# A change to a kernel

A Trainium2 kernel in raw Bass. Each change is traced through the code before it is run; then its result is given, and at the end why.

## The inputs

From the reference program:

~~~python
D_MODEL = 1024
BATCH = 1
SEQ = 512
DEPTH = 1
DEC_BATCH = 8
DEC_SEQ = 1
PAST_LEN = 4096
PAGE_SIZE = 128
D_MIX = D_MODEL
D_REC = D_MIX // 2
D_CONV = D_MIX - D_REC
REC_HEADS = 8
REC_HEAD_DIM = D_REC // REC_HEADS
REC_CONV_W = 4
RG_C = 8.0
CONF_CONV_W = 31
N_MEM = 256
XA_HEADS = 4
XA_HEAD_DIM = D_MODEL // XA_HEADS
N_EXPERTS = 64
TOP_K = 8
N_GROUPS = 8
TOPK_GROUPS = 4
D_EXPERT = D_MODEL // 4
D_SHARED = D_EXPERT
ROUTED_SCALE = 2.5
EXPERT_BLOCK = 128
LN_EPS = 1e-5
ALPHA = (2 * DEPTH) ** 0.25
BETA = (8 * DEPTH) ** -0.25
kernel_name = 'hymba_griffin_conformer_moe_decoder_step'
~~~

The reference program's inputs, by name, type and shape:

~~~text
x_prompt: float32 [1, 512, 1024]
x_sample: float32 [8, 1, 1024]
mem_prompt: float32 [1, 256, 1024]
state_rglru_h: float32 [1, 8, 512]
state_rglru_conv: float32 [1, 8, 3, 512]
state_dwconv: float32 [1, 8, 30, 512]
cache_mem_k: float32 [1, 8, 256, 4, 256]
cache_mem_v: float32 [1, 8, 256, 4, 256]
w_in: float32 [1, 1024, 2048]
b_in: float32 [1, 2048]
w_conv_a: float32 [1, 4, 512]
b_conv_a: float32 [1, 512]
w_rg_a: float32 [1, 8, 64, 64]
b_rg_a: float32 [1, 512]
w_rg_x: float32 [1, 8, 64, 64]
b_rg_x: float32 [1, 512]
rg_lambda: float32 [1, 512]
w_conv_b: float32 [1, 31, 512]
b_conv_b: float32 [1, 512]
ln_c_g: float32 [1, 512]
ln_c_b: float32 [1, 512]
w_out: float32 [1, 1024, 1024]
ln1_g: float32 [1, 1024]
ln1_b: float32 [1, 1024]
w_q: float32 [1, 1024, 1024]
w_k: float32 [1, 1024, 1024]
w_v: float32 [1, 1024, 1024]
w_o: float32 [1, 1024, 1024]
ln2_g: float32 [1, 1024]
ln2_b: float32 [1, 1024]
w_router: float32 [1, 1024, 64]
router_bias: float32 [1, 64]
w1_e: float32 [1, 64, 1024, 256]
w3_e: float32 [1, 64, 1024, 256]
w2_e: float32 [1, 64, 256, 1024]
w1_s: float32 [1, 1024, 256]
w3_s: float32 [1, 1024, 256]
w2_s: float32 [1, 256, 1024]
ln3_g: float32 [1, 1024]
ln3_b: float32 [1, 1024]
~~~

## The kernel

This version passes the check below. Parts that the changes do not touch are left out, as marked.

~~~python
from contextlib import ExitStack
import math
import concourse.bass as bass
from concourse import mybir
ALU = mybir.AluOpType
ACT = mybir.ActivationFunctionType
AX = mybir.AxisListType
F32 = mybir.dt.float32
I32 = mybir.dt.int32
U32 = mybir.dt.uint32
BF16 = mybir.dt.bfloat16
P = 128
D = 1024
KC = D // P
SEQ, NS = 512, 8
T = SEQ + NS
HALF = T // 2
RC = 4
TT = 5
N_MEM, XH, XD = 256, 4, 256
E, FE, TOPK = 64, 256, 8
WA, WB = 4, 31
# ... lines 23 to 27 left out
NROW = T * TOPK
FAR = 8192.0
LCAP = 64
ROUNDS = (T + CAP - LCAP + CAP - 1) // CAP
# ... lines 32 to 34 left out
PAR_SPEC = [("b_in", 16), ("w_conv_a", 16), ("b_conv_a", 4), ("b_rg_a", 4), ("b_rg_x", 4), ("rg_lambda", 4),
            ("b_conv_b", 4), ("ln_c_g", 4), ("ln_c_b", 4), ("ln1_g", 8), ("ln1_b", 8), ("ln2_g", 8), ("ln2_b", 8)]
PAR_AT = {}
_row = 0
for _n, _k in PAR_SPEC:
# ... lines 40 to 46 stand in the diff
GROUPS += [(f"ra{c}", "A") for c in range(RC)] + [(f"ri{c}", "A") for c in range(RC)]
GROUPS += [("k0", "A"), ("cmean", "V"), ("k1", "A"), ("cvar", "A"), ("kt0", "A"), ("kt1", "A"), ("hlast", "V")]
GROUPS += [(f"wo{c}", "V") for c in range(KC)] + [("mean1", "V"), ("v1a", "A"), ("var1", "A"), ("v1b", "A")]
GROUPS += [(f"q{c}", "A") for c in range(KC)] + [("qs", "A")]
ATTENTION = ["sc0", "sc1", "sc2", "pt0", "sc3", "pt1", "pt2", "pt3", "o0", "o1", "o2", "o3", "o4", "o5", "o6", "o7",
             "xa0", "xa1", "ssT", "xa2", "spT", "xa3"]
GROUPS += [(name, "V" if name[0] == "x" else "A") for name in ATTENTION]
GROUPS += [(f"xa{c}", "V") for c in range(4, KC)]
GROUPS += [("mean2a", "V"), ("var2a", "A"), ("os", "A"), ("osT", "A")]
GROUPS += [(f"xb{c}", "V") for c in range(KC)]
GROUPS += [("h1a0", "A"), ("mean2b", "V"), ("h3a0", "V"), ("var2b", "A"), ("h1b0", "A"), ("rt0", "A"),
           ("rt1", "A"), ("x20", "A"), ("rtT", "A"), ("x21", "A"), ("x22", "A")]
GROUPS += [("h3b0", "V"), ("h1a1", "A"), ("h3a1", "V"), ("h1b1", "A"), ("key", "V"), ("h3b1", "V"), ("beaten", "V"),
           ("swT", "A"), ("x23", "A"), ("sorted", "V"), ("order", "V"), ("x24", "A"), ("rank", "V"), ("count", "V")]
GROUPS += [(f"so{t}", "V") for t in range(TT)]
# ... lines 62 to 72 stand in the diff
def is_light(n):
    return n % NB in LIGHT
def lights(k):
    return len(LIGHT) * (k // NB) + sum(1 for l in LIGHT if l <= k % NB)
# ... lines 77 to 82 left out
def width(t):
    return P if t < TT - 1 else NS
def decoder_step(nc: bass.Bass, ins, outs):
    I = ins
    (o_yp, o_ys, o_hp, o_cap, o_cbp, o_mk, o_mv, o_hs, o_cas, o_cbs) = outs
    with ExitStack() as ctx:
        def sb(name, shape, dt=F32):
            return ctx.enter_context(nc.sbuf_tensor(name, shape, dt))
        def sem(name):
            return ctx.enter_context(nc.semaphore(name))
        x2_rows = nc.dram_tensor("x2_rows", [T, D], F32)
        q_rows = nc.dram_tensor("q_rows", [NS, D], F32)
        y_rows = nc.dram_tensor("y_rows", [NROW, D], F32)
        arena = sb("arena", [P, 3 * 8192])
        act_mem = sb("act_mem", [P, A_SIZE])
        kv_mem = sb("kv_mem", [P, 4096])
        mk_mem = sb("mk_mem", [P, 2048])
        ident = sb("ident", [P, P])
# ... lines 101 to 103 left out
        par = sb("par", [P, NPAR])
# ... lines 105 to 111 left out
        small = sb("small", [P, 44])
        order = sb("order", [1, E], I32)
        psum = ctx.enter_context(nc.psum_tensor("psum", [P, 4, D], F32))
# ... lines 115 to 120 left out
        xT = rows(A0, KC)
# ... lines 122 to 125 left out
        x_tok = act_mem[:, A3:A3 + TT * D].rearrange("p (t n) -> p t n", t=TT)
        raw_par = act_mem[0:P, A1:A1 + P]
        raw_wcb = act_mem[0:P, A1 + P:A1 + 2 * P]
# ... lines 129 to 152 left out
        sp = mk_mem[0:32, 1344:1600]
# ... lines 154 to 157 left out
        base = act_mem[:, A1:A1 + TT * D].rearrange("p (t n) -> p t n", t=TT)
# ... lines 159 to 180 left out
        idx_y = sb("idx_y", [P, NB], U32)
        idx_x = sb("idx_x", [P, NB], U32)
        over = sb("over", [P, 1], I32)
        ln3g, ln3b = kv_mem[:, 0:1024], kv_mem[:, 1024:2048]
        R = [kv_mem[:, 2048 + 320 * n:2368 + 320 * n].rearrange("p (t e) -> p t e", t=TT) for n in range(6)]
        score_t = kv_mem[0:E, 0:T]
# ... lines 187 to 203 left out
        slots_r = gate_w[:, 0, 2, 0:CAP]
        slots2 = gate_w[:, 0, 3, :]
        sw = kv_mem[:, 3328:3968].rearrange("p (t n) -> p t n", t=TT)
        wr = gate_w[:, 1, :, :].rearrange("p c n -> p (c n)").rearrange("p (k e) -> p k e", k=KC)
# ... lines 208 to 214 stand in the diff
            return wcb[:, c:(WB - 1) * RC:RC].unsqueeze(1).broadcast_to([P, NS, WB - 1])
        def value_cache(b):
            return cache(0, b) if b < 4 else cache(2, b - 4)
        def wslot(n):
            return arena[:, 8192 * n:8192 * n + 8192].rearrange("p (k n) -> p k n", k=KC)
        def cache(n, b):
            return arena[:, 8192 * n + 2048 * b:8192 * n + 2048 * b + 2048].rearrange("p (m n) -> p m n", m=2)
        def ew(n):
            at = 6144 * n
            return (arena[:, at:at + 4096].rearrange("p (w k n) -> p w k n", w=2, k=KC),
                    arena[:, at + 4096:at + 6144].rearrange("p (k n) -> p k n", k=2))
        q_all = arena[:, 0:NS * D].rearrange("p (b n) -> p b n", b=NS)
        w1s = arena[:, 16384:18432].rearrange("p (k n) -> p k n", k=KC)
        w3s = arena[:, 18432:20480].rearrange("p (k n) -> p k n", k=KC)
        w2s = arena[:, 20480:22528].rearrange("p (k n) -> p k n", k=2)
        s_full = sem("s_full")
        s_emA = sem("s_emA")
        s_emV = sem("s_emV")
        s_par = sem("s_par")
# ... lines 234 to 244 stand in the diff
        s_stateout = sem("s_stateout")
        s_kout = sem("s_kout")
        s_const = sem("s_const")
        s_gwz = sem("s_gwz")
        s_late = sem("s_late")
        s_v = sem("s_v")
# ... lines 251 to 278 left out
        s_val = [sem(f"s_val{n}") for n in range(NS // 2)]
# ... lines 280 to 287 left out
        s_sw = sem("s_sw")
        s_perm = sem("s_perm")
        s_selp = sem("s_selp")
# ... lines 291 to 297 stand in the diff
        m_ip = sem("m_ip")
        m_idx = sem("m_idx")
        m_iv = sem("m_iv")
# ... lines 301 to 311 left out
        m_yv = sem("m_yv")
        m_s = [sem(f"m_s{n}") for n in range(2)]
        m_z = sem("m_z")
# ... lines 315 to 322 stand in the diff
        s_sd = sem("s_sd")
        s_var = sem("s_var")
        s_res = sem("s_res")
        def emptied(eng, g):
            who = GROUPS[g][1]
            n = sum(1 for _, w in GROUPS[:g + 1] if w == who)
            eng.wait_ge(s_emA if who == "A" else s_emV, n)
        def wait_out(eng, name):
            emptied(eng, GID[name])
        def wait_full(eng, name):
            eng.wait_ge(s_full, GID[name] + 1)
        def bank(name):
            return psum[:, PAIR.get(name, GID[name] % 4), :]
        def two(ap):
            return ap.rearrange("p (h n) -> p h n", h=2)[:, :, 0:HALF]
        def load_parameters(eng, spec, s):
            for name, k in spec:
                a = I[name][0]
                src = a.rearrange("j (c p) -> (j c) p", p=P) if name == "w_conv_a" else a.rearrange("(c p) -> c p", p=P)
                eng.dma_start(raw_par[PAR_AT[name]:PAR_AT[name] + k, :], src).then_inc(s, 16)
        block = ctx.enter_context(nc.Block())
# ... lines 344 to 354 stand in the diff
                sp.dma_start(wslot(slot), src.rearrange("(k p) n -> p k n", p=P)).then_inc(s_load[n], 16)
            def big_cache(n, slot, src, b0):
                for b in range(4):
                    sp.dma_start(cache(slot, b), src[0, b0 + b].rearrange("(p m) h d -> p m (h d)", m=2)).then_inc(
                        s_load[n], 16)
            big(2, 2, I["w_v"][0])
            wait_out(sp, "cb")
            sp.dma_start(mem_tok, I["mem_prompt"][0].rearrange("(m p) n -> p m n", p=P)).then_inc(s_mem, 16)
            wait_full(sp, "zs3")
            big(3, 0, I["w_k"][0])
            wait_full(sp, "zg3")
            big(4, 1, I["w_out"][0])
# ... lines 367 to 369 left out
            sp.dma_start(wr, I["w_router"][0].rearrange("(k p) e -> p k e", p=P)).then_inc(s_wr, 16)
# ... lines 371 to 376 left out
            big(5, 0, I["w_q"][0])
# ... lines 378 to 393 left out
            for b in range(NS):
                sp.dma_start(q_all[:, b, :], q_rows[b:b + 1, :].broadcast_to([P, D])).then_inc(s_qall[b // 2], 16)
            def values(b):
                sp.dma_start(value_cache(b), I["cache_mem_v"][0, b].rearrange("(p m) h d -> p m (h d)", m=2)).then_inc(
# ... lines 398 to 402 left out
            for n in range(4):
                sp.dma_start(wslot(1)[:, :, 256 * n:256 * n + 256], w_o[:, :, 256 * n:256 * n + 256]).then_inc(s_wo[n], 16)
# ... lines 405 to 407 left out
            sp.wait_ge(s_ss, NS)
# ... lines 409 to 411 left out
            sp.dma_start(w1s, I["w1_s"][0].rearrange("(k p) n -> p k n", p=P)).then_inc(s_load[8], 16)
            sp.dma_start(w3s, I["w3_s"][0].rearrange("(k p) n -> p k n", p=P)).then_inc(s_load[8], 16)
            sp.dma_start(w2s, I["w2_s"][0].rearrange("(k p) n -> p k n", p=P)).then_inc(s_load[8], 16)
            def expert(n, e, s):
                wu, wd = ew(n)
                sp.dma_start(wu[:, 0], I["w1_e"][0, e].rearrange("(p k) n -> p k n", k=KC)).then_inc(s, 16)
                sp.dma_start(wu[:, 1], I["w3_e"][0, e].rearrange("(p k) n -> p k n", k=KC)).then_inc(s, 16)
                sp.dma_start(wd, I["w2_e"][0, e].rearrange("(k p) n -> p k n", p=P)).then_inc(s, 16)
# ... lines 420 to 423 left out
            sp.dma_start(ln3g, I["ln3_g"][0].rearrange("(a n) -> a n", a=1).broadcast_to([P, D])).then_inc(s_lnw, 16)
            sp.dma_start(ln3b, I["ln3_b"][0].rearrange("(a n) -> a n", a=1).broadcast_to([P, D])).then_inc(s_lnw, 16)
# ... lines 426 to 438 left out
            n_max = sp.value_load(over[0:1, 0:1], min_val=0, max_val=T + CAP)
# ... lines 440 to 443 left out
            for p in range(2):
                sp.wait_ge(m_s[p], 16 * (E // 2))
            sp.wait_ge(s_done, 1)
# ... lines 447 to 457 stand in the diff
            sp.wait_ge(s_stateout, 16 * 2)
            sp.wait_ge(s_kout, 16 * 2)
        @block.gpsimd
        def _(gp):
            load_parameters(gp, PAR_SPEC[8:], s_par2)
            gp.memset(ident[:, :], 0.0).then_inc(s_const, 1)
            gp.dma_start(st_h, I["state_rglru_h"][0]).then_inc(s_state, 16)
            gp.dma_start(st_ca, I["state_rglru_conv"][0].rearrange("b j n -> (b j) n")).then_inc(s_state, 16)
            for r in range(2):
                gp.dma_start(st_cb[:, r, :], I["state_dwconv"][0, 4 * r:4 * r + 4].rearrange("b j n -> (b j) n")).then_inc(s_state, 16)
            gp.wait_ge(s_const, 1)
            gp.affine_select(out=ident[:, :], in_=ident[:, :], compare_op=ALU.not_equal, fill=1.0, base=0,
                             pattern=[[-1, P]], channel_multiplier=1).then_inc(s_const, 1)
            gp.memset(mean_d[:, :], 1.0 / D).then_inc(s_const, 1)
# ... lines 472 to 477 stand in the diff
                for q in range(2):
                    gp.dma_start(gate_w[64 * q:64 * q + 64, m, :, 64 * q:64 * q + 64],
                                 I[name][0].rearrange("(c q) i j -> q i c j", q=2)[q]).then_inc(s_gw, 16)
            gp.dma_start(o_cas[0, :, 0:WA - 2, :], I["state_rglru_conv"][0, :, 1:WA - 1, :]).then_inc(s_stateout, 16)
            gp.dma_start(o_cbs[0, :, 0:WB - 2, :], I["state_dwconv"][0, :, 1:WB - 1, :]).then_inc(s_stateout, 16)
            wait_out(gp, "cb")
            for c in range(RC):
                gp.tensor_tensor(cprod_b[:, c], cbT[:, c, :].rearrange("p (b j) -> p b j", b=NS), wb_row(c),
                                 ALU.mult).then_inc(s_convp, 1)
            gp.wait_ge(s_glu, RC)
            for c in range(RC):
                gp.tensor_scalar(cT[:, c, SEQ:T], gluT[:, c, SEQ:T], wb_tap(c, WB - 1), col("b_conv_b", c),
# ... lines 490 to 492 left out
            gp.iota(slots, pattern=[[1, CAP]], base=0, channel_multiplier=0, allow_small_or_imprecise_dtypes=True).then_inc(s_late, 1)
            gp.wait_ge(s_late, 2)
            gp.affine_select(out=tri, in_=tri, compare_op=ALU.is_gt, fill=0.0, base=0, pattern=[[1, P]],
                             channel_multiplier=-1).then_inc(s_late, 1)
# ... lines 497 to 501 left out
            gp.iota(row8, pattern=[[0, TT]], base=0, channel_multiplier=TOPK,
                    allow_small_or_imprecise_dtypes=True).then_inc(s_late, 1)
            gp.iota(tile8, pattern=[[TOPK * P, TT]], base=-int(FAR), channel_multiplier=0,
                    allow_small_or_imprecise_dtypes=True).then_inc(s_late, 1)
            gp.wait_ge(s_late, 7)
            gp.affine_select(out=rmask[:, 4:5], in_=rmask[:, 4:5], compare_op=ALU.is_gt, fill=0.0, base=NS,
                             pattern=[[0, 1]], channel_multiplier=-1).then_inc(s_late, 1)
            gp.affine_select(out=tri8, in_=tri8, compare_op=ALU.is_gt, fill=0.0, base=0, pattern=[[1, 8], [-1, 8]],
                             channel_multiplier=0).then_inc(s_late, 1)
            gp.dma_start(rbias, I["router_bias"][0].rearrange("(a n) -> a n", a=1).broadcast_to([P, E])).then_inc(s_rt, 16)
# ... lines 512 to 597 left out
            n_max = gp.value_load(over[0:1, 0:1], min_val=0, max_val=T + CAP)
            with gp.If(n_max > CAP):
# ... lines 600 to 603 left out
                with gp.Fori(1, E * (ROUNDS - 1) + 1) as i:
# ... lines 605 to 608 left out
                    gp.wait_ge(f_sem["ya"], i)
                    gp.wait_ge(f_sem["yv"], i)
                    gp.sem_inc(m_go, 1)
                    scatter(0, 0, f_sem["s"])
# ... lines 613 to 626 stand in the diff
                g = GID[name]
                if g >= 4:
                    emptied(pe, g - 4)
                return bank(name)
            def mm(out, lhsT, rhs, first, last):
                return pe.matmul(out, lhsT, rhs, start=first, stop=last)
            def wide(name, w, act, ks, before=None):
                ps = open_group(name)
                for n, k in enumerate(ks):
                    if before is not None:
                        before(k)
                    for h in range(2):
                        last = mm(ps[:, 512 * h:512 * h + HALF], w(k), act(k)[:, HALF * h:HALF * h + HALF],
                                  n == 0, n == len(ks) - 1)
                last.then_inc(s_full, 1)
# ... lines 642 to 665 stand in the diff
                for c in range(RC):
                    turn(ps[:, NS * c:NS * c + NS], st_h[:, c * P:(c + 1) * P], NS)
                for c in range(RC):
                    last = turn(ps[:, 32 + 24 * c:32 + 24 * c + 24], st_ca[:, c * P:(c + 1) * P], 24)
                last.then_inc(s_full, 1)
                ps = open_group("cb")
                for c in range(RC):
                    for r in range(2):
# ... lines 674 to 685 stand in the diff
                at = (j + RC) % (2 * RC)
                wide(name, lambda k: wslot(1)[:, k, at * P:(at + 1) * P], lambda k: xT[:, k, :], range(KC))
            pe.wait_ge(s_mem, 16)
            for g in range(2):
                ps = open_group(f"mt{g}")
                for c in range(4):
                    for m in range(2):
                        last = turn(ps[:, 256 * c + P * m:256 * c + P * m + P], mem_tok[:, m, (4 * g + c) * P:(4 * g + c + 1) * P])
                last.then_inc(s_full, 1)
            def memory(names, w, s, first=0):
                pe.wait_ge(s, 16)
                for m, name in enumerate(names, first):
                    ps = open_group(name)
                    for k in range(KC):
                        for n in range(2):
                            last = mm(ps[:, 512 * n:512 * n + 512], memT[:, k, m * P:(m + 1) * P],
                                      w[:, k, 512 * n:512 * n + 512], k == 0, k == KC - 1)
                    last.then_inc(s_full, 1)
            wait_out(pe, "mt1")
            memory(("v0",), wslot(2), s_load[2])
            wait_out(pe, "zu3")
            pe.wait_ge(s_glu, RC)
            ps = open_group("tails")
            for c in range(RC):
                turn(ps[0:38, c * P:(c + 1) * P], uT[:, c, T - 38:T])
            for c in range(RC):
                last = turn(ps[0:38, 512 + c * P:512 + (c + 1) * P], gluT[:, c, T - 38:T])
            last.then_inc(s_full, 1)
# ... lines 714 to 721 left out
            def norm_var(name, w, sqs, n):
                wide(name, lambda k: w[:, :], lambda k: sqs[:, k, :], range(n),
                     before=lambda k: pe.wait_ge(s_sq, norm_at[0] + k + 1))
# ... lines 725 to 732 left out
            for g in range(2):
# ... lines 734 to 737 left out
                last.then_inc(s_full, 1)
# ... lines 739 to 742 left out
            last.then_inc(s_full, 1)
# ... lines 744 to 753 left out
            def value_half(name, n):
# ... lines 755 to 758 left out
                last.then_inc(s_full, 1)
# ... lines 760 to 765 left out
            for j in range(KC):
                wide(f"q{j}", lambda k: wslot(0)[:, k, j * P:(j + 1) * P], lambda k: xT[:, k, :], range(KC),
                     before=(lambda k: pe.wait_ge(s_ln, RC + k + 1)) if j == 0 else None)
# ... lines 769 to 772 left out
            last.then_inc(s_full, 1)
            def scores(t):
# ... lines 775 to 779 left out
                last.then_inc(s_full, 1)
            def turn_probs(t):
# ... lines 782 to 787 left out
                last.then_inc(s_full, 1)
            def prompt_out(j):
# ... lines 790 to 794 left out
                last.then_inc(s_full, 1)
            def turn_sample_scores():
                ps = open_group("ssT")
                pe.wait_ge(s_ss, NS)
                for m in range(2):
                    last = turn(ps[0:32, m * P:(m + 1) * P], ss[:, m, :])
                last.then_inc(s_full, 1)
            def turn_sample_probs():
# ... lines 803 to 806 left out
                last.then_inc(s_full, 1)
            def half_wide(name, w, act, ks, h, before=None):
# ... lines 809 to 813 left out
                last.then_inc(s_full, 1)
# ... lines 815 to 837 left out
            def half_var(name, h):
                half_wide(name, lambda k: mean_d[:, :], lambda k: sq[:, k, :], range(KC), h,
                          before=lambda k: pe.wait_ge(s_sq, norm_at[0] + k + 1))
# ... lines 841 to 853 left out
            last.then_inc(s_full, 1)
# ... lines 855 to 859 left out
            last.then_inc(s_full, 1)
# ... lines 861 to 874 left out
            def router(name, h, before=None):
# ... lines 876 to 880 left out
                last.then_inc(s_full, 1)
            def turn_x(t):
# ... lines 883 to 886 left out
                last.then_inc(s_full, 1)
            router("rt0", 0)
            router("rt1", 1, before=lambda k: pe.wait_ge(s_ln, RC + 2 * KC + k + 1))
# ... lines 890 to 895 left out
            last.then_inc(s_full, 1)
# ... lines 897 to 910 left out
            mm(ps[0:E, 512:513], key_bias, ones[0:1, 0:1], False, True).then_inc(s_full, 1)
# ... lines 912 to 914 left out
            mm(ps[:, 0:1], beats.rearrange("p h e -> p (h e)"), ones[0:E, 0:1], True, True).then_inc(s_full, 1)
# ... lines 916 to 920 left out
            last.then_inc(s_full, 1)
# ... lines 922 to 928 left out
            last.then_inc(s_full, 1)
            ps = open_group("order")
            mm(ps[0:1, 0:E], expert_no, perm_b, True, True).then_inc(s_full, 1)
# ... lines 932 to 937 left out
            last.then_inc(s_full, 1)
# ... lines 939 to 941 left out
            last.then_inc(s_full, 1)
            wait_out(pe, "h1b1")
            wait_out(pe, "h3b1")
            def shared_out(t):
# ... lines 946 to 957 left out
                last.then_inc(s_full, 1)
# ... lines 959 to 1070 left out
            n_max = pe.value_load(over[0:1, 0:1], min_val=0, max_val=T + CAP)
            with pe.If(n_max > CAP):
                pe.wait_ge(m_ya, E)
                pe.wait_ge(m_yv, heavies(E - 1))
                with pe.Fori(0, E * (ROUNDS - 1)) as i:
# ... lines 1076 to 1079 left out
                    pe.wait_ge(f_sem["xc"], i + 1)
                    pe.wait_ge(f_sem["w"], 48 * i + 48)
                    up(0, 0).then_inc(f_sem["h"], 1)
                    pe.wait_ge(f_sem["hd"], i + 1)
# ... lines 1084 to 1101 stand in the diff
            load_parameters(act, PAR_SPEC[:8], s_par)
            act.dma_start(raw_wcb[0:WB * RC, :], I["w_conv_b"][0].rearrange("j (c p) -> (j c) p", p=P)).then_inc(s_wcbl, 16)
# ... lines 1104 to 1112 stand in the diff
            act.activation(c8[:, 1, :], c8[:, 0, :], ACT.Exp, scale=-1.0).then_inc(s_c8e, 1)
            for c in range(RC):
                empty(f"zv{c}", halves(gluT[:, c, :]), ACT.Identity, bias=col("b_in", 8 + c))
            for c in range(RC):
# ... lines 1117 to 1124 left out
            for g in range(2):
                wait_full(act, f"mt{g}")
                act.activation(memT[:, 4 * g:4 * g + 4, :], bank(f"mt{g}").rearrange("p (c m) -> p c m", c=4), ACT.Copy).then_inc(s_emA, 1)
            wait_full(act, "v0")
            act.activation(v_tok[:, 0, :], bank("v0"), ACT.Copy).then_inc(s_emA, 1)
            wait_full(act, "tails")
            act.activation(tail[:, :, :], bank("tails")[0:38, :].rearrange("p (m n) -> p m n", m=2), ACT.Copy).then_inc(s_emA, 1)
# ... lines 1132 to 1145 left out
            act.activation(k_tok[:, 0, :], bank("k0"), ACT.Copy).then_inc(s_emA, 1)
# ... lines 1147 to 1160 left out
            act.activation(k_tok[:, 1, :], bank("k1"), ACT.Copy).then_inc(s_emA, 1)
# ... lines 1162 to 1166 left out
            act.activation(memT_late, memT[:, :, P:2 * P], ACT.Copy).then_inc(s_memc, 1)
            act.wait_ge(s_memc, 1)
            for g in range(2):
                wait_full(act, f"kt{g}")
                act.activation(keyT[:, 4 * g:4 * g + 4, :], bank(f"kt{g}").rearrange("p (c m) -> p c m", c=4), ACT.Copy).then_inc(s_emA, 1)
# ... lines 1172 to 1175 left out
            act.activation(v_tok[:, 1, 0:512], bank("v1a")[:, 0:512], ACT.Copy).then_inc(s_emA, 1)
# ... lines 1177 to 1179 left out
            act.activation(v_tok[:, 1, 512:1024], bank("v1b")[:, 0:512], ACT.Copy).then_inc(s_emA, 1)
# ... lines 1181 to 1184 left out
            act.activation(q_s, bank("qs")[0:NS, :], ACT.Copy).then_inc(s_emA, 1)
            def softmax_exp(t):
# ... lines 1187 to 1196 left out
                last.then_inc(s_emA, 1)
            def take_probs(t):
                wait_full(act, f"pt{t}")
                act.activation(prT[:, :, t * P:(t + 1) * P], bank(f"pt{t}").rearrange("p (k n) -> p k n", k=KC), ACT.Copy).then_inc(s_emA, 1)
            def take_out(j):
                wait_full(act, f"o{j}")
                act.activation(oT[:, j, 0:SEQ], bank(f"o{j}")[:, 0:SEQ], ACT.Copy).then_inc(s_emA, 1)
            for name in ATTENTION:
                if name == "ssT":
                    act.wait_ge(s_smax, 5)
                    act.activation(sp, bank("ssT")[0:32, 0:N_MEM], ACT.Exp, bias=small[0:32, 25:26], scale=XD ** -0.5,
                                   accum_out=small[0:32, 26:27]).then_inc(s_emA, 1)
                elif name == "spT":
                    act.wait_ge(s_weigh, 1)
                    wait_full(act, "spT")
                    act.activation(weigh_diag, bank("spT")[:, 0:64].rearrange("p (m b h) -> p m h b", m=2, h=XH),
                                   ACT.Copy).then_inc(s_emA, 1)
# ... lines 1214 to 1221 left out
            def half_squares(h):
                for k in range(KC):
                    act.wait_ge(s_sub, norm_at[0] + k + 1)
                    act.activation(half(sq[:, k, :], h), half(xT[:, k, :], h), ACT.Square).then_inc(s_sq, 1)
            def half_root(name, h):
                wait_full(act, name)
                act.activation(half(rstd[:, :], h), bank(name)[:, 0:HALF], ACT.Sqrt, bias=eps_t[:, 0:1]).then_inc(s_emA, 1)
# ... lines 1229 to 1234 left out
            def shared_silu(name, h):
                wait_full(act, name)
                act.activation(half(sh1[:, "ab".index(name[2]), :], h), bank(name)[:, 0:HALF], ACT.Silu).then_inc(s_emA, 1)
# ... lines 1238 to 1244 left out
            last.then_inc(s_emA, 1)
            wait_full(act, "osT")
            act.activation(oT[:, :, SEQ:T], bank("osT")[:, 0:64].rearrange("p (j b) -> p j b", j=KC), ACT.Copy).then_inc(s_emA, 1)
# ... lines 1248 to 1253 left out
            for h in range(2):
                wait_full(act, f"rt{h}")
                act.activation(score_t[:, HALF * h:HALF * h + HALF], bank(f"rt{h}")[0:E, 0:HALF], ACT.Sigmoid).then_inc(s_emA, 1)
            def take_x(t):
                w = width(t)
                wait_full(act, f"x2{t}")
                act.activation(base[0:w, t, :], bank(f"x2{t}")[0:w, :], ACT.Copy).then_inc(s_emA, 1)
                emptied(act, GID[f"x2{t}"])
                act.dma_start(x2_rows[t * P:t * P + w, :], base[0:w, t, :]).then_inc(s_x2out, 16)
# ... lines 1263 to 1265 left out
            act.activation(R[0][:, 0:4, :], bank("rtT")[:, 0:4 * E].rearrange("p (t e) -> p t e", t=4), ACT.Copy).then_inc(s_ssum, 1)
            act.activation(R[0][0:NS, 4, :], bank("rtT")[0:NS, 4 * E:5 * E], ACT.Copy).then_inc(s_emA, 1)
# ... lines 1268 to 1272 left out
            act.activation(swT, bank("swT")[:, 0:T], ACT.Copy).then_inc(s_emA, 1)
# ... lines 1274 to 1293 left out
            def h_step(n, n_light):
                act.wait_ge(m_ht, n_light)
                act.activation(hidT[:, n % 2, 0:P], psum[:, 2, 512 * (n % 2) + 256:512 * (n % 2) + 256 + P],
                               ACT.Copy).then_inc(m_hc, 1)
# ... lines 1298 to 1328 left out
            n_max = act.value_load(over[0:1, 0:1], min_val=0, max_val=T + CAP)
# ... lines 1330 to 1338 left out
            for n, t in enumerate(LAST_ORDER):
                w = width(t)
                act.wait_ge(s_var, n + 1)
                act.activation(small[0:w, 36:37], small[0:w, 35:36], ACT.Sqrt, bias=eps_t[0:w, 0:1]).then_inc(s_sd, 1)
                dst = o_yp[0, t * P:(t + 1) * P, :] if t < 4 else o_ys[:, 0, :]
                act.wait_ge(s_res, n + 1)
                act.dma_start(dst, base[0:w, t, :]).then_inc(s_final, 16)
        @block.vector
        def _(dve):
            count = [0]
            def chain(ins):
                count[0] += 1
                ins.then_inc(s_v, 1)
# ... lines 1352 to 1360 stand in the diff
            wait_full(dve, "st")
            link(dve.tensor_copy(h0t[:, :, :], bank("st")[:, 0:32].rearrange("p (c b) -> p c b", c=RC)))
            dve.tensor_copy(caT, bank("st")[:, 32:128].rearrange("p (c b) -> p c b", c=RC)).then_inc(s_emV, 1)
            wait_full(dve, "cb")
            chain(dve.tensor_copy(cbT[:, 0:2, :], bank("cb")[:, 0:480].rearrange("p (c b) -> p c b", c=2)))
            dve.tensor_copy(cbT[:, 2:4, :], bank("cb")[:, 512:992].rearrange("p (c b) -> p c b", c=2)).then_inc(s_emV, 1)
            lam = par[:, PAR_AT["rg_lambda"]:PAR_AT["rg_lambda"] + RC]
# ... lines 1368 to 1385 left out
            def conv_sample(x, state, out, taps, wtap, wrow, bias, c):
                link(dve.tensor_scalar(out[:, c, SEQ:T], x[:, c, SEQ:T], wtap(taps - 1), bias, ALU.mult, ALU.add))
# ... lines 1388 to 1415 left out
            dve.tensor_tensor(cT[:, :, SEQ:T], cT[:, :, SEQ:T], csum_b, ALU.add).then_inc(s_convs, 1)
# ... lines 1417 to 1444 left out
            def norm_mean(mean, x, n):
                wait_full(dve, mean)
                for k in range(n):
                    ins = dve.tensor_tensor(halves(x[:, k, :]), halves(x[:, k, :]), two(bank(mean)), ALU.subtract)
                    if k < n - 1:
                        ins.then_inc(s_sub, 1)
                    else:
                        ins.then_inc(s_emV, 1)
# ... lines 1453 to 1466 left out
            for c in range(RC):
                dve.wait_ge(s_v, done[c])
                dve.tensor_tensor(h[c][:, SEQ:T], h[c][:, SEQ:T], b[c][:, SEQ:T], ALU.add).then_inc(s_h, 1)
# ... lines 1470 to 1476 left out
            dve.tensor_copy(tail[0:9, 0, :], bank("hlast")[0:9, 0:512]).then_inc(s_emV, 1)
            def residual(name, k):
                wait_full(dve, name)
                dve.scalar_tensor_tensor(halves(xT[:, k, :]), halves(xT[:, k, :]), ALPHA, two(bank(name)),
                                         ALU.mult, ALU.add).then_inc(s_emV, 1)
                wait_out(dve, name)
                if k > 0:
                    first = xT[:, 0, :] if k == 1 else xsum[:, 0, :]
                    ins = dve.tensor_tensor(xsum[:, 0, :], first, xT[:, k, :], ALU.add)
                    if k < KC - 1:
                        link(ins)
                    else:
                        ins.then_inc(s_xsum, 1)
# ... lines 1490 to 1493 left out
            def softmax_max(t):
# ... lines 1495 to 1497 left out
                dve.tensor_scalar(small[:, o + 4:o + 8], small[:, o:o + 4], -XD ** -0.5, None, ALU.mult).then_inc(s_smax, 1)
            def softmax_scale(t):
# ... lines 1500 to 1506 left out
                for h in range(XH):
                    pr = probs[:, t % 2, h, :]
                    ins = dve.tensor_scalar(pr, pr, small[:, 27 + h:28 + h], None, ALU.mult)
                    if h < XH - 1:
                        chain(ins)
                ins.then_inc(s_prob, 1)
            def sample_scores(b):
# ... lines 1514 to 1518 left out
                for m in range(2):
                    for h in range(XH):
                        ins = dve.tensor_tensor_reduce(junk, kc[:, m, XD * h:XD * h + XD], q_all[:, b, XD * h:XD * h + XD],
# ... lines 1522 to 1524 left out
                ins.then_inc(s_ss, 1)
# ... lines 1526 to 1538 left out
            def half_residual(name, h):
# ... lines 1540 to 1542 left out
                dve.scalar_tensor_tensor(x, x, ALPHA, bank(name)[:, 0:HALF], ALU.mult, ALU.add).then_inc(s_emV, 1)
                wait_out(dve, name)
                if k > 0:
                    total = half(xsum[:, 0, :], h)
                    ins = dve.tensor_tensor(total, half(xT[:, 0, :], h) if k == 1 else total, x, ALU.add)
                    if k < KC - 1:
                        link(ins)
                    else:
                        ins.then_inc(s_xsum, 1)
            def half_center(name, h):
                wait_full(dve, name)
                for k in range(KC):
                    x = half(xT[:, k, :], h)
                    ins = dve.tensor_tensor(x, x, bank(name)[:, 0:HALF], ALU.subtract)
                    if k < KC - 1:
                        ins.then_inc(s_sub, 1)
                    else:
                        ins.then_inc(s_emV, 1)
# ... lines 1561 to 1568 left out
            def gated(name, h):
# ... lines 1570 to 1572 left out
                dve.tensor_tensor(half(shT[:, j, :], h), half(sh1[:, j, :], h), bank(name)[:, 0:HALF], ALU.mult).then_inc(s_emV, 1)
# ... lines 1574 to 1577 left out
            dve.tensor_scalar(small[0:32, 25:26], small[0:32, 24:25], -XD ** -0.5, None, ALU.mult).then_inc(s_smax, 1)
            wait_out(dve, "ssT")
            link(dve.reciprocal(small[0:32, 31:32], small[0:32, 26:27]))
            dve.tensor_scalar(sp, sp, small[0:32, 31:32], None, ALU.mult).then_inc(s_prob, 1)
# ... lines 1582 to 1642 left out
            dve.sem_inc(s_emV, 1)
# ... lines 1644 to 1648 left out
            dve.tensor_copy(rank_col, bank("beaten")[:, 0:1]).then_inc(s_emV, 1)
# ... lines 1650 to 1661 left out
            sorted_part(share_p, E).then_inc(s_emV, 1)
            wait_out(dve, "sorted")
            wait_full(dve, "order")
            dve.tensor_copy(order[:, :], bank("order")[0:1, 0:E]).then_inc(s_emV, 1)
# ... lines 1666 to 1678 left out
            dve.tensor_scalar(place[:, :, 0:E], place[:, :, 0:E], 1.0, None, ALU.subtract).then_inc(s_emV, 1)
            wait_full(dve, "count")
            link(dve.tensor_tensor(mk_mem[:, 520:584], bank("count")[:, 0:E], bump, ALU.add))
            dve.tensor_reduce(cmax, mk_mem[:, 520:584], AX.X, ALU.max).then_inc(s_emV, 1)
# ... lines 1683 to 1686 left out
            def shared_sum(t):
# ... lines 1688 to 1691 left out
                dve.scalar_tensor_tensor(base[0:w, t, :], base[0:w, t, :], ALPHA, bank(f"so{t}")[0:w, :],
                                         ALU.mult, ALU.add).then_inc(s_emV, 1)
# ... lines 1694 to 1777 left out
            n_max = dve.value_load(over[0:1, 0:1], min_val=0, max_val=T + CAP)
            with dve.If(n_max > CAP):
# ... lines 1780 to 1785 left out
                dve.scalar_tensor_tensor(spill, place[:, :, 0:E], float(LCAP), bump.unsqueeze(1).broadcast_to([P, TT, E]),
                                         ALU.is_ge, ALU.mult).then_inc(f_sem["fix"], 1)
# ... lines 1788 to 1799 left out
                    dve.wait_ge(f_sem["sl"], i + 1)
                    hd(0).then_inc(f_sem["hd"], 1)
                    dve.wait_ge(f_sem["y"], i + 1)
                    yh(0, 0).then_inc(f_sem["yv"], 1)
# ... lines 1804 to 1831 stand in the diff
        'w_conv_b', 'b_conv_b', 'ln_c_g', 'ln_c_b', 'w_out', 'ln1_g', 'ln1_b', 'w_q', 'w_k', 'w_v', 'w_o', 'ln2_g',
        'ln2_b', 'w_router', 'router_bias', 'w1_e', 'w3_e', 'w2_e', 'w1_s', 'w3_s', 'w2_s', 'ln3_g', 'ln3_b']
_OUTS = [(1, 512, 1024), (8, 1, 1024), (1, 1, 512), (1, 1, 3, 512), (1, 1, 30, 512), (1, 1, 256, 4, 256),
         (1, 1, 256, 4, 256), (1, 8, 512), (1, 8, 3, 512), (1, 8, 30, 512)]
def kernel(**inputs):
# ... lines 1837 to 1841 left out
    arrays, ins = {}, {}
    for name in _INS:
        a = _np.ascontiguousarray(inputs[name])
        arrays[f"in_{name}_dram"] = a
        ins[name] = nc.dram_tensor(f"in_{name}_dram", a.shape, _mybir.dt.from_np(a.dtype), kind="ExternalInput").ap()
    outs = [nc.dram_tensor(f"out_{i}_dram", shape, _mybir.dt.float32, kind="ExternalOutput").ap()
            for i, shape in enumerate(_OUTS)]
    decoder_step(nc, ins, outs)
    r = _run(nc, [arrays], core_ids=[0])
    return tuple(r.results[0][f"out_{i}_dram"] for i in range(len(_OUTS)))
~~~

## The check

Each version is built for the chip and then run in the instruction-level simulator with its race detector on. The run must end, and the outputs must be finite and agree with the reference within bounds. A version can fail by a data race, a semaphore race, a deadlock, NaN or inf, wrong values, a read of memory that it has not written, or a refusal by the build. The simulator fills memory that was never written with NaN and refuses most reads of bytes that still belong to an earlier tile.

## Change 1, to the kernel above

~~~diff
--- before.py
+++ after.py
@@ -40,7 +40,7 @@
     PAR_AT[_n] = _row
     _row += _k
 NPAR = _row
-GROUPS = [(f"x{c}", "AV"[c % 2]) for c in range(KC)] + [("par", "V")]
+GROUPS = [(f"x{t}", "AV"[t % 2]) for t in range(TT)] + [("par", "V")]
 GROUPS += [(f"zv{c}", "A") for c in range(RC)] + [("st", "V"), ("cb", "V")] + [(f"zs{c}", "A") for c in range(RC)]
 GROUPS += [(f"zu{c}", "A") for c in range(RC)] + [(f"zg{c}", "A") for c in range(RC)]
 GROUPS += [("mt0", "A"), ("mt1", "A"), ("v0", "A"), ("tails", "A")]
@@ -62,11 +62,7 @@
 GID = {name: g for g, (name, _) in enumerate(GROUPS)}
 SORT_CONSTS = 11 + NB + len(LIGHT)
 LAST_ORDER = [4, 0, 1, 2, 3]
-PARTS = [(0, 3), (3, 5), (5, 7), (7, 8)]
-POOL_ROWS = (1, 4)
-PE_ROWS = [(2,), (3,), (5,), ()]
-DVE_ROWS = [(0,), (), (6,), (7,)]
-SMALL_ROWS = [(0, 2), (3,), (5, 6), (7,)]
+TOK = P // TOPK
 PAIR = {f"so{t}": (t + 2) % 3 for t in range(TT)}
 A0, A1, A2, A3, A4 = 0, 4160, 8320, 12480, 16640
 A_SIZE = A4 + 2080
@@ -208,7 +204,8 @@
         rounds_t = small[:, 38:38 + ROUNDS - 1]
         far2 = small[:, 43:44]
         st6 = sb("st6", [P, 2, 6])
-        y_in = [arena[:, 8192 * n:8192 * n + 8192].rearrange("p (j n) -> p j n", j=TOPK) for n in range(3)]
+        y_in = [arena[:, 8192 * n:8192 * n + 8192].rearrange("p (s l n) -> p s l n", s=2, l=4) for n in range(3)]
+        sum_rows = sb("sum_rows", [P, 2, 2 * TOK])
         def wb_tap(c, j):
             return wcb[:, j * RC + c:j * RC + c + 1]
         def wb_row(c):
@@ -234,11 +231,11 @@
         s_par2 = sem("s_par2")
         s_wcbl = sem("s_wcbl")
         s_state = sem("s_state")
-        s_x = sem("s_x")
+        s_x = [sem(f"s_x{t}") for t in range(TT)]
         s_gw = sem("s_gw")
         s_mem = sem("s_mem")
         s_load = [sem(f"s_load{n}") for n in range(9)]
-        s_win = [sem(f"s_win{n}") for n in range(4)]
+        s_win = [sem(f"s_win{n}") for n in range(KC)]
         s_wo = [sem(f"s_wo{n}") for n in range(4)]
         s_out = sem("s_out")
         s_tailout = sem("s_tailout")
@@ -291,7 +288,6 @@
         s_order = sem("s_order")
         s_table = sem("s_table")
         s_over = sem("s_over")
-        s_rowv = sem("s_rowv")
         s_abs = sem("s_abs")
         s_w = [sem(f"s_w{n}") for n in range(4)]
         m_oh = sem("m_oh")
@@ -315,8 +311,8 @@
         m_go = sem("m_go")
         f_sem = {n: sem("f_" + n) for n in ("w", "oh", "ip", "iv", "idx", "g", "xt", "xc", "h", "sl", "hd", "y", "ya",
                                             "yv", "s", "it", "fix")}
-        s_yin = [[sem(f"s_yin{q}{n}") for n in range(3)] for q in range(len(PARTS))]
-        s_ypool = sem("s_ypool")
+        s_yin = [[sem(f"s_yin{q}{n}") for n in range(3)] for q in range(2)]
+        s_sumc = sem("s_sumc")
         s_ysum = sem("s_ysum")
         s_final = sem("s_final")
         s_fin = sem("s_fin")
@@ -344,11 +340,11 @@
         @block.sync
         def _(sp):
             for t in range(4):
-                sp.dma_start(x_tok[:, t, :], I["x_prompt"][0, t * P:(t + 1) * P, :]).then_inc(s_x, 16)
-            sp.dma_start(x_tok[0:NS, 4, :], I["x_sample"][:, 0, :]).then_inc(s_x, 16)
+                sp.dma_start(x_tok[:, t, :], I["x_prompt"][0, t * P:(t + 1) * P, :]).then_inc(s_x[t], 16)
+            sp.dma_start(x_tok[0:NS, 4, :], I["x_sample"][:, 0, :]).then_inc(s_x[4], 16)
             w_in = I["w_in"][0].rearrange("(k p) n -> p k n", p=P)
             for k in range(KC):
-                sp.dma_start(wslot(0)[:, k, :], w_in[:, k, 1024:2048]).then_inc(s_win[k // 2], 16)
+                sp.dma_start(wslot(0)[:, k, :], w_in[:, k, 1024:2048]).then_inc(s_win[k], 16)
             for k in range(KC):
                 sp.dma_start(wslot(1)[:, k, :], w_in[:, k, 0:1024]).then_inc(s_load[1], 16)
             def big(n, slot, src):
@@ -447,11 +443,14 @@
             for n, t in enumerate(LAST_ORDER):
                 w = width(t)
                 if n >= 3:
-                    sp.wait_ge(s_rowv, n - 2)
-                for q, (j0, j1) in enumerate(PARTS):
-                    sp.dma_start(y_in[n % 3][0:w, j0:j1, :],
-                                 y_rows[t * D:t * D + w * TOPK, :].rearrange("(p j) n -> p j n", j=TOPK)[:, j0:j1, :]).then_inc(
-                        s_yin[q][n % 3], 16)
+                    sp.wait_ge(s_ysum, n - 2)
+                y = y_rows[t * D:t * D + w * TOPK, :]
+                if w < P:
+                    sp.dma_start(y_in[n % 3][0:w * TOPK, 0, 0, :], y).then_inc(s_yin[0][n % 3], 16)
+                    continue
+                for s in range(2):
+                    sp.dma_start(y_in[n % 3][:, s], y.rearrange("(l s p) n -> s p l n", l=4, s=2)[s]).then_inc(
+                        s_yin[s][n % 3], 16)
             sp.wait_ge(s_out, 16 * (2 + 2))
             sp.wait_ge(s_final, 16 * TT)
             sp.wait_ge(s_tailout, 16 * 4)
@@ -472,6 +471,13 @@
             gp.memset(mean_c[:, :], 1.0 / 512).then_inc(s_const, 1)
             gp.memset(ones[:, :], 1.0).then_inc(s_const, 1)
             gp.memset(eps_t[:, :], EPS).then_inc(s_const, 1)
+            gp.memset(sum_rows[:, :, :], 1.0).then_inc(s_sumc, 1)
+            gp.wait_ge(s_sumc, 1)
+            gp.affine_select(out=sum_rows[:, :, :], in_=sum_rows[:, :, :], compare_op=ALU.is_ge, fill=0.0, base=0,
+                             pattern=[[P, 2], [-TOPK, 2 * TOK]], channel_multiplier=1).then_inc(s_sumc, 1)
+            gp.wait_ge(s_sumc, 2)
+            gp.affine_select(out=sum_rows[:, :, :], in_=sum_rows[:, :, :], compare_op=ALU.is_ge, fill=0.0, base=TOPK - 1,
+                             pattern=[[-P, 2], [TOPK, 2 * TOK]], channel_multiplier=-1).then_inc(s_sumc, 1)
             gp.memset(gate_w[:, :, :, :], 0.0).then_inc(s_gwz, 1)
             gp.wait_ge(s_gwz, 1)
             for m, name in enumerate(("w_rg_a", "w_rg_x")):
@@ -613,14 +619,6 @@
                     gp.wait_ge(f_sem["s"], 16 * i)
                     gp.sem_inc(f_sem["it"], 1)
             gp.sem_inc(s_done, 1)
-            for n, t in enumerate(LAST_ORDER):
-                w = width(t)
-                rows_in = y_in[n % 3][0:w]
-                gp.wait_ge(s_yin[0][n % 3], 16 * (n // 3 + 1))
-                gp.tensor_tensor(rows_in[:, 0, :], rows_in[:, 0, :], rows_in[:, POOL_ROWS[0], :], ALU.add).then_inc(s_ypool, 1)
-                gp.wait_ge(s_ypool, 2 * n + 1)
-                gp.wait_ge(s_yin[1][n % 3], 16 * (n // 3 + 1))
-                gp.tensor_tensor(rows_in[:, 0, :], rows_in[:, 0, :], rows_in[:, POOL_ROWS[1], :], ALU.add).then_inc(s_ypool, 1)
         @block.tensor
         def _(pe):
             def open_group(name):
@@ -642,24 +640,36 @@
             def turn(out, in_, n=P):
                 return pe.transpose(out, in_, ident[0:n, 0:n])
             pe.wait_ge(s_const, 2)
-            pe.wait_ge(s_x, 16 * TT)
-            for c in range(KC):
-                ps = open_group(f"x{c}")
-                for t in range(TT):
-                    w = width(t)
-                    last = turn(ps[:, t * P:t * P + w], x_tok[0:w, t, c * P:(c + 1) * P], w)
+            for t in range(TT):
+                pe.wait_ge(s_x[t], 16)
+                w = width(t)
+                ps = open_group(f"x{t}")
+                for c in range(KC):
+                    last = turn(ps[:, w * c:w * c + w], x_tok[0:w, t, c * P:(c + 1) * P], w)
                 last.then_inc(s_full, 1)
-            pe.wait_ge(s_const, 6)
-            pe.wait_ge(s_par, 16 * 8)
-            pe.wait_ge(s_par2, 16 * (len(PAR_SPEC) - 8))
-            pe.wait_ge(s_wcbl, 16)
-            ps = open_group("par")
-            turn(ps[:, 0:NPAR], raw_par[0:NPAR, :], NPAR)
-            turn(ps[:, 512:512 + WB * RC], raw_wcb[0:WB * RC, :], WB * RC).then_inc(s_full, 1)
-            def first_weights(k):
-                wait_out(pe, f"x{k}")
-                if k % 2 == 0:
-                    pe.wait_ge(s_win[k // 2], 16 * 2)
+            def turn_parameters():
+                pe.wait_ge(s_const, 6)
+                pe.wait_ge(s_par, 16 * 8)
+                pe.wait_ge(s_par2, 16 * (len(PAR_SPEC) - 8))
+                pe.wait_ge(s_wcbl, 16)
+                ps = open_group("par")
+                turn(ps[:, 0:NPAR], raw_par[0:NPAR, :], NPAR)
+                turn(ps[:, 512:512 + WB * RC], raw_wcb[0:WB * RC, :], WB * RC).then_inc(s_full, 1)
+            first = 3
+            for c in range(first):
+                open_group(f"zv{c}")
+            wait_out(pe, "x3")
+            wait_out(pe, "x4")
+            for k in range(KC):
+                pe.wait_ge(s_win[k], 16)
+                for c in range(first):
+                    for h in range(2):
+                        last = mm(bank(f"zv{c}")[:, 512 * h:512 * h + HALF], wslot(0)[:, k, c * P:(c + 1) * P],
+                                  xT[:, k, HALF * h:HALF * h + HALF], k == 0, k == KC - 1)
+                    if k == KC - 1:
+                        last.then_inc(s_full, 1)
+                if k == KC - 2:
+                    turn_parameters()
             def turn_states():
                 pe.wait_ge(s_state, 16 * 4)
                 ps = open_group("st")
@@ -674,12 +684,11 @@
                         at = 512 * (c // 2) + 240 * (c % 2) + 120 * r
                         last = turn(ps[:, at:at + 120], st_cb[:, r, c * P:(c + 1) * P], 120)
                 last.then_inc(s_full, 1)
-            for j in range(2 * RC):
+            for j in range(first, 2 * RC):
                 if j == RC:
                     turn_states()
                 name = ("zv", "zs")[j // RC] + str(j % RC)
-                wide(name, lambda k: wslot(0)[:, k, j * P:(j + 1) * P], lambda k: xT[:, k, :], range(KC),
-                     before=first_weights if j == 0 else None)
+                wide(name, lambda k: wslot(0)[:, k, j * P:(j + 1) * P], lambda k: xT[:, k, :], range(KC))
             pe.wait_ge(s_load[1], 16 * KC)
             for j in range(2 * RC):
                 name = ("zu", "zg")[j // RC] + str(j % RC)
@@ -1084,18 +1093,24 @@
                     down(0, 0).then_inc(f_sem["y"], 1)
             pe.wait_ge(m_ya, E)
             pe.wait_ge(m_yv, heavies(E - 1))
+            pe.wait_ge(s_sumc, 3)
             for n, t in enumerate(LAST_ORDER):
                 w = width(t)
-                if w < P:
-                    continue
+                lanes = 4 if w == P else 1
                 if n >= 4:
-                    pe.wait_ge(s_rowv, n - 3)
-                for q in range(3):
-                    pe.wait_ge(s_yin[q][n % 3], 16 * (n // 3 + 1))
-                    for j in PE_ROWS[q]:
-                        for h in range(2):
-                            last = mm(psum[0:w, n % 4, 512 * h:512 * h + 512], ident[0:w, 0:w],
-                                      y_in[n % 3][0:w, j, 512 * h:512 * h + 512], j == 2, j == 5)
+                    pe.wait_ge(s_res, n - 3)
+                ps = psum[:, n % 4, :]
+                for h in range(2):
+                    for l in range(lanes):
+                        mm(ps[32 * l:32 * l + 32, 512 * h:512 * h + 512], ident[0:w, 32 * l:32 * l + 32],
+                           base[0:w, t, 512 * h:512 * h + 512], True, False)
+                for s in range(2 if w == P else 1):
+                    pe.wait_ge(s_yin[s][n % 3], 16 * (n // 3 + (0 if n % 3 == 0 and n > 0 and s == 1 else 1)))
+                    k = min(P, w * TOPK)
+                    for h in range(2):
+                        for l in range(lanes):
+                            last = mm(ps[32 * l:32 * l + 32, 512 * h:512 * h + 512], sum_rows[0:k, s, :],
+                                      y_in[n % 3][0:k, s, l, 512 * h:512 * h + 512], False, s == 1 or w < P)
                 last.then_inc(s_ysum, 1)
         @block.scalar
         def _(act):
@@ -1104,9 +1119,11 @@
             def empty(name, out, func=ACT.Copy, **kw):
                 wait_full(act, name)
                 act.activation(out, two(bank(name)), func, **kw).then_inc(s_emA, 1)
-            for c in range(0, KC, 2):
-                wait_full(act, f"x{c}")
-                act.activation(xT[:, c, :], bank(f"x{c}")[:, 0:T], ACT.Copy).then_inc(s_emA, 1)
+            for t in range(0, TT, 2):
+                w = width(t)
+                wait_full(act, f"x{t}")
+                act.activation(xT[:, :, t * P:t * P + w], bank(f"x{t}")[:, 0:KC * w].rearrange("p (c t) -> p c t", c=KC),
+                               ACT.Copy).then_inc(s_emA, 1)
             wait_out(act, "par")
             act.activation(c8[:, 0, :], par[:, PAR_AT["rg_lambda"]:PAR_AT["rg_lambda"] + RC], ACT.Abs).then_inc(s_abs, 1)
             act.wait_ge(s_abs, 1)
@@ -1352,9 +1369,9 @@
                 return count[0]
             def link(ins):
                 dve.wait_ge(s_v, chain(ins))
-            for c in range(1, KC, 2):
-                wait_full(dve, f"x{c}")
-                dve.tensor_copy(xT[:, c, :], bank(f"x{c}")[:, 0:T]).then_inc(s_emV, 1)
+            for t in range(1, TT, 2):
+                wait_full(dve, f"x{t}")
+                dve.tensor_copy(xT[:, :, t * P:t * P + P], bank(f"x{t}").rearrange("p (c t) -> p c t", c=KC)).then_inc(s_emV, 1)
             wait_full(dve, "par")
             link(dve.tensor_copy(par[:, :], bank("par")[:, 0:NPAR]))
             dve.tensor_copy(wcb[:, :], bank("par")[:, 512:512 + WB * RC]).then_inc(s_emV, 1)
@@ -1804,28 +1821,15 @@
             dve.wait_ge(s_lnw, 32)
             for m, t in enumerate(LAST_ORDER):
                 w = width(t)
-                x = base[0:w, t, :]
-                for q in range(len(PARTS)):
-                    if q == 3 and w == P:
-                        dve.wait_ge(s_ysum, m)
-                        link(dve.tensor_tensor(x, x, psum[0:w, m % 4, :], ALU.add))
-                    if q == 0:
-                        dve.wait_ge(s_ypool, 2 * (m + 1))
-                    else:
-                        dve.wait_ge(s_yin[q][m % 3], 16 * (m // 3 + 1))
-                    for j in (DVE_ROWS if w == P else SMALL_ROWS)[q]:
-                        ins = dve.tensor_tensor(x, x, y_in[m % 3][0:w, j, :], ALU.add)
-                        if j < TOPK - 1:
-                            link(ins)
-                ins.then_inc(s_rowv, 1)
-                dve.wait_ge(s_rowv, m + 1)
+                x, total = base[0:w, t, :], psum[0:w, m % 4, :]
+                dve.wait_ge(s_ysum, m + 1)
                 for n in range(2):
-                    link(dve.bn_stats(st6[0:w, n, :], base[0:w, t, 512 * n:512 * n + 512]))
+                    link(dve.bn_stats(st6[0:w, n, :], total[:, 512 * n:512 * n + 512]))
                 dve.bn_aggr(small[0:w, 34:36], st6[0:w, :, :]).then_inc(s_var, 1)
                 dve.wait_ge(s_var, m + 1)
                 dve.wait_ge(s_sd, m + 1)
                 link(dve.reciprocal(small[0:w, 37:38], small[0:w, 36:37]))
-                link(dve.scalar_tensor_tensor(x, x, small[0:w, 34:35], ln3g[0:w, :], ALU.subtract, ALU.mult))
+                link(dve.scalar_tensor_tensor(x, total, small[0:w, 34:35], ln3g[0:w, :], ALU.subtract, ALU.mult))
                 dve.scalar_tensor_tensor(x, x, small[0:w, 37:38], ln3b[0:w, :], ALU.mult, ALU.add).then_inc(s_res, 1)
 _INS = ['x_prompt', 'x_sample', 'mem_prompt', 'state_rglru_h', 'state_rglru_conv', 'state_dwconv', 'cache_mem_k',
         'cache_mem_v', 'w_in', 'b_in', 'w_conv_a', 'b_conv_a', 'w_rg_a', 'b_rg_a', 'w_rg_x', 'b_rg_x', 'rg_lambda',
~~~

### Trace

1. Hunks in order.
   - `GROUPS`: eight x groups become five.
   - `PARTS`, `POOL_ROWS` and the other row tables go, and `TOK` = 16 arrives.
   - `y_in` is viewed as [P, 2, 4, 1024], and `sum_rows` [P, 2, 32] is new.
   - `s_x` becomes five semaphores and `s_win` eight. `s_rowv` and `s_ypool` go, `s_yin` shrinks to 2x3, and `s_sumc` is added.
   - SP: x and w_in loads use the new semaphores, and the final y loads are relaid.
   - Pool builds `sum_rows` and loses its final adds.
   - PE: token-tile transposes, zv0 to zv2 interleaved over k, `par` in the middle, and final sums by matmul in pairs n % 4.
   - ACT and DVE empty x by token tile. DVE takes its statistics from PSUM.

2. Transposes. For t = 0, w = 128, chunk c goes to columns 128c, up to 1024, so each output stays inside one bank. For t = 4, w = 8, chunks go to columns 8c, and ACT reads `0:KC * w` = 64 columns as (c t). ACT takes t = 0, 2, 4 and DVE takes 1, 3, matching `"AV"[t % 2]`. The destinations xT[:, :, 0:128] to xT[:, :, 512:520] cover all 520 columns. PE waits `s_x[t]` at 16, one DMA each.

3. Does opening zv before par break the count or the pairs? The ids are x0..x4 = 0..4, par = 5, zv0..zv2 = 6, 7, 8, on pairs 2, 3, 0, while par has pair 1. Opening zv0, zv1 and zv2 waits for x2, x3 and x4, and par waits for x1. `s_full` is 5 after x, 6 at k = 6 for par, and 7, 8, 9 at k = 7. A wait on par needs 6 and one on zv0 needs 7, so both match. zv3 has id 9, pair 1, and waits for par. `wait_out(pe, "x3")` needs V = 2 and `wait_out(pe, "x4")` needs A = 3, so every copy into xT is done before the first product. All eight `s_win` are waited before j = 3 starts.

4. Could par deadlock? It needs x1 emptied and parameter loads that wait for nothing in PSUM. ACT waits for par only after its x copies, and DVE empties par directly. No cycle forms.

5. `sum_rows` on Pool. The first select keeps p + 128s - 8m >= 0, the second keeps 7 - p - 128s + 8m >= 0. What stays is m = (p + 128s) // 8: p = 0, s = 0 gives 0, and p = 127, s = 1 gives 31. Both in-place selects wait on `s_sumc`, and PE waits for 3. `s_const` is untouched. The tensor costs 256 bytes per partition; the printed lines do not give the total.

6. Row layout. `(l s p)` makes row 256l + 128s + p, so token 32l + (128s + p) // 8. The output partitions are 32l + m, the same token. The last row, l = 3, s = 1, p = 127, is 1023, token 127. For t = 4, 64 rows start at 4096 and end at 4160 = NROW. There k = 64 and columns 8 to 31 of `sum_rows[0:64, 0]` are zero. All 64 rows read are loaded, so no unwritten byte enters.

7. Accumulation bits. Each (h, l) pair is its own bank and 32-partition quadrant. The Trainium skill's PSUM page says the first-matmul flag clears the bank in the written quadrants only. Four starts at l = 0..3 clear four different quadrants, and the later products add. Output partitions 0, 32, 64 and 96 are legal column tiles by its TensorE page.

8. The odd wait `16 * (n // 3 + (0 if ... else 1))`.
   - n = 0 uses slot 0, s = 0 only: 16.
   - n = 1 and n = 2 wait for 16 on slots 1 and 2.
   - n = 3 on slot 0: s = 0 needs 32, and two loads reached it. s = 1 needs 16, because tile 4 never raised `s_yin[1][0]`.
   - n = 4 on slot 1 needs 32 for both.

   Every value is the exact total. SP reloads slot 0 after `s_ysum` 1 and slot 1 after 2.

9. Final PSUM reuse. n = 0..3 take pairs 0..3 and n = 4 takes pair 0 after `s_res` >= 1, which DVE raises after its last read of total 0. Earlier expert readers of these pairs are covered by `m_ya` = E and `m_yv` = heavies(E-1). In the overflow branch, the identity products no longer stand behind `s_yin`, and the last `f_sem["y"]` readers are not waited for in the printed lines. That needs n_max > CAP. CAP is left out, while the mean load is 520 * 8 / 64 = 65 rows, so the branch is probably not entered.

10. PE now reads `base`. DVE's `shared_sum` writes it, and the expert halves that raise `m_yv` appear to follow on the in-order Vector queue; those lines are left out. DVE overwrites `base[0:w, t]` only after `s_ysum` m + 1, and ACT stores after `s_res`. The normalising instruction has one PSUM tensor input, which is legal, and `st6` and `small` keep their waits.

11. Ids after par shift by three. so0 moves from 130 to 127, while `PAIR` still gives it pair 2. Pair 2 was that of `order` (126, four back) and is now that of `count` (126, one back). `open_group` alone waits only for `order` (123). Does anything hold so0 for `count`? In the earlier version so1 on pair 0 already needed `rank`, and so3 needed so0, neither covered by g - 4. The body of `shared_out` must therefore carry further waits, and it is left out. Whether they cover `count` is not printed.

12. Weighing. Layout, counts, flags and slot reuse all close. The riskiest new access is PE's rewrite of pair 0 at n = 4, closed by `pe.wait_ge(s_res, n - 3)`. The remaining doubts, so0's pair and the overflow branch, rest on lines left out; if either bites, it would be as a race on PSUM. The forecast is a pass, with reserve for those.

Verdict before the run: it passes the check (chance of passing: 62 in 100).

### Result

The version failed with a data race.

~~~text
PsumBankConflict: PSUM bank conflict (core 0): DVE READ(psum) and the earlier PE WRITE(psum) both use PSUM bank 4, partitions 0-31, and nothing orders them: the earlier instruction is PE instruction #1210 and engine DVE is only synchronized with PE instructions through #1207.
Prior Instruction I-2212 :  PE Matmult out=[dt.float32@psum_set+2048:[[4096, 128], [1, 512]]] in=[dt.float32@arena_set+21504:[[24576, 128], [1, 512]], dt.float32@act_mem_set+14040:[[18720, 128], [1, 128]]] start_tensor_calc=False stop_tensor_calc=True tile_size=(128, 128) tile_position=(0, 0) 
Current Instruction I-5832 : DVE TensorTensor wait:S[s_full]>=127 out=[dt.float32@mk_mem_set+520:[[2048, 128], [1, 64]]] in=[dt.float32@psum_set+2048:[[4096, 128], [1, 64]], dt.float32@act_mem_set+15456:[[18720, 128], [1, 64]]] op=AluOpType.add  update:S[s_v]++1
~~~

## Trying a fix

Step 11 left this open. `s_full` >= 127 is the wait for `count` (id 126); `psum_set+2048`, bank 4, is its pair 2. PE #1210 is most likely so0's product, pair 2 by `PAIR`; before it PE waits for `order`, not for `count`. PE must wait for `count` to be emptied.

~~~diff
--- before.py
+++ after.py
@@ -952,4 +952,5 @@
             wait_out(pe, "h1b1")
             wait_out(pe, "h3b1")
+            wait_out(pe, "count")
             def shared_out(t):
                 w = width(t)
~~~

The new wait puts so0 behind DVE's reads of `count`, and behind `rank` and `order`. so3 and so4 keep their unchanged left-out waits. DVE empties `count` before any so group, so a cycle is unlikely. No semaphore or space is added. What remains is a second fault behind this one, in the new final sums or the overflow branch; a pass is likely. Chance of passing: 82 in 100.

The patched version passed the check.

The pass confirms that PE's missing wait for `count` was the fault; the patched version was not run on a chip. The patch cures it. It gives up the overlap of `so0`'s products with DVE's emptying of `count`. That `so3` and `so4` "keep their unchanged left-out waits" was a guess at lines not printed. The run does not show that the overflow branch was entered.

## Why change 1 failed

Between the numbered groups, a PSUM pair must be emptied before PE reuses it; that rule comes from the kernel's code. Before the change `so0` was 130, and `g - 4` named `order`, 126, the last holder of its pair. The Trainium skill's PSUM page says that a PE write and a DVE read in one bank and quadrant at the same time raise a hardware collision, with wrong data read. By the code, a write that comes before the read destroys the count. A chip is exposed to harm; not run.

The trace in hindsight. Step 11 had the right numbers and went wrong at its close. It argued from `so1` and `rank`, and from `so3` and `so0`, that `shared_out` "must therefore carry further waits", and step 12 forecast a pass. Step 12 also called PE's rewrite of pair 0 at n = 4 the riskiest new access; the access that failed was `so0`'s write to pair 2.

Waits that serve `so1` or `so3` need not stand before `so0`. The printed code showed that `so0` needed no further wait before the change. The shift removed that match, and no printed hunk adds a wait for `count`.

Step 9's overflow doubt concerns lines that the patched version also has. The pass does not settle it, since the branch may not be entered. The `s_yin` totals in step 8 and the ids in step 3 hold.

To carry over. When a change shifts group ids while some groups keep fixed PSUM pairs, recompute at the boundary who last held each fixed pair, and check that a wait before its reuse covers the emptying of that group, by its own count or by a later count of the same emptying engine. Waits inferred for a later group need not cover the first one.
